# A change to a kernel

A Trainium2 kernel in Tile for eight cores. Each change is traced through the code before it is run; then its result is given, and at the end why.

## The inputs

From the reference program:

~~~python
D_MODEL = 1024
BATCH = 1
SEQ = 1024
DEPTH = 2
N_MIXERS = 4
BLOCK = 128
CONV_K = 4
ROPE_THETA = 10000.0
EPS = 1e-6
LN_EPS = 1e-5
DEEPNORM_ALPHA = (2 * DEPTH) ** 0.25
DEEPNORM_BETA = (8 * DEPTH) ** -0.25
GDN_HEADS = 8
GDN_DK = 128
GDN_DV = 128
GDN_CHUNK = 64
GDN_QK = GDN_HEADS * GDN_DK
GDN_V = GDN_HEADS * GDN_DV
GDN_CONV = 2 * GDN_QK + GDN_V
GDN_IN = GDN_CONV + GDN_V + 2 * GDN_HEADS
SWA_HEADS = 16
SWA_KV_HEADS = 2
SWA_HD = 64
SWA_WINDOW = 128
SWA_Q = SWA_HEADS * SWA_HD
SWA_KV = SWA_KV_HEADS * SWA_HD
SWA_IN = SWA_Q + 2 * SWA_KV + SWA_Q
FOX_HEADS = 16
FOX_HD = 64
FOX_W = FOX_HEADS * FOX_HD
FOX_IN = 4 * FOX_W + FOX_HEADS
MLSTM_HEADS = 8
MLSTM_DQK = 64
MLSTM_DV = 128
MLSTM_CHUNK = 64
MLSTM_QKW = MLSTM_HEADS * MLSTM_DQK
MLSTM_V = MLSTM_HEADS * MLSTM_DV
MLSTM_IN = 2 * MLSTM_QKW + 3 * MLSTM_V + 2 * MLSTM_HEADS
kernel_name = "hybrid_interleaved_gdn_swa_fox_mlstm"
~~~

The reference program's inputs, by name, type and shape, before any split over the cores:

~~~text
x: bfloat16 [1, 1024, 1024]
a_w_in: bfloat16 [1, 1024, 4112]
a_conv: bfloat16 [1, 4, 3072]
a_a_log: bfloat16 [1, 8]
a_dt_bias: bfloat16 [1, 8]
a_norm_g: bfloat16 [1, 128]
a_w_out: bfloat16 [1, 1024, 1024]
b_w_in: bfloat16 [1, 1024, 2304]
b_sinks: bfloat16 [1, 16]
b_w_out: bfloat16 [1, 1024, 1024]
c_w_in: bfloat16 [0, 1024, 4112]
c_f_bias: bfloat16 [0, 16]
c_q_norm: bfloat16 [0, 64]
c_k_norm: bfloat16 [0, 64]
c_w_out: bfloat16 [0, 1024, 1024]
d_w_in: bfloat16 [0, 1024, 4112]
d_conv: bfloat16 [0, 4, 1024]
d_gate_bias: bfloat16 [0, 16]
d_norm_g: bfloat16 [0, 128]
d_w_out: bfloat16 [0, 1024, 1024]
ln_g: bfloat16 [2, 1024]
ln_b: bfloat16 [2, 1024]
~~~

## The kernel

This version passes the check below.

~~~python
import numpy as np
import ml_dtypes
import concourse.bass as bass
from concourse import mybir
from concourse.libnrt import ArmIdentity
from concourse.kernels.custom_comms.operand import get_peer_info
BF = mybir.dt.bfloat16
F32 = mybir.dt.float32
ACT = mybir.ActivationFunctionType
ALU = mybir.AluOpType
AX = mybir.AxisListType
GROUPS = [list(range(8))]
PHYS = {ArmIdentity(k, n=128).logical: ArmIdentity(k, n=128).pa for k in range(128)}
ALPHA = float(4.0 ** 0.25)
EPS, LN_EPS = 1e-6, 1e-5
NEG = -1.0e30
def input_shard_spec():
    return {}
def _constants():
    p = np.arange(128)
    eye = np.eye(128)
    upper = (p[:, None] <= p[None, :]).astype(np.float64)
    strict_u = (p[:, None] < p[None, :]).astype(np.float64)
    lvl = []
    for l in range(7):
        s = 1 << l
        colblk = np.arange(64) // s
        lvl.append(((p[:, None] // (2 * s) == colblk[None, :]) & (p[:, None] % (2 * s) >= s)).astype(np.float64))
    rot = np.zeros((128, 128))
    for h in (0, 64):
        for d in range(32):
            rot[h + d + 32, h + d] = -1.0
            rot[h + d, h + d + 32] = 1.0
    ones = np.ones((128, 128))
    mats = [eye, upper, ones, strict_u, rot] + lvl
    cst = np.concatenate(mats, axis=1).astype(ml_dtypes.bfloat16)
    inv = 10000.0 ** (-np.arange(32, dtype=np.float32) / np.float32(32.0))
    pos = np.arange(1024, dtype=np.float32)
    ang = (pos[None, :] * np.tile(inv, 4).astype(np.float32)[:, None]).astype(np.float32)
    cs = np.stack([np.cos(ang), np.sin(ang)]).reshape(2, 128, 8, 128).transpose(2, 1, 0, 3)
    i = p[:, None]
    prev = np.where(p[None, :] > i, 0.0, NEG)
    cur = np.where(p[None, :] <= i, 0.0, NEG)
    mk = []
    for r in range(8):
        row = np.concatenate([np.full((128, 128), NEG) if r == 0 else prev, cur], axis=1)
        mk.append(np.concatenate([row, row], axis=1))
    cs = np.ascontiguousarray(cs.reshape(8, 128, 256)).astype(ml_dtypes.bfloat16)
    mk = np.stack(mk).astype(ml_dtypes.bfloat16)
    return cst, cs, mk
class Op:
    __slots__ = ("calls", "opts", "reads", "writes", "deps", "succ", "prio", "idx", "start", "end", "tiles", "lat", "key", "eng", "kind", "boost")
class Rec:
    POOL_OF = {"ps": 8}
    def __init__(self, nc, limits):
        self.nc, self.limits = nc, limits
        self.eng = dict(V=nc.vector, S=nc.scalar, P=nc.gpsimd, T=nc.tensor)
        self.ops = []
        self.t0 = 0.0
        self.arrive = []
        self.boost = 0.0
        self.noMerge = False
    @staticmethod
    def region(ap):
        t = ap.tensor
        size = 1
        for d in t.shape[1:]:
            size *= int(d)
        gran = 1 if size <= 64 else 16
        try:
            off = int(ap.offset)
            pats = [(int(a), int(b)) for a, b in list(ap.ap)[1:]]
        except Exception:
            return t, frozenset(range(0, (size + gran - 1) // gran))
        base = off % size
        idx = np.array([base])
        for st_, n_ in pats:
            if st_ == 0:
                continue
            idx = (idx[:, None] + np.arange(n_)[None, :] * st_).reshape(-1)
        return t, frozenset(np.unique(idx // gran).tolist())
    @staticmethod
    def is_ap(x):
        return hasattr(x, "tensor") and hasattr(x, "ap") and not hasattr(x, "mls")
    @staticmethod
    def psum(ap):
        return "PSUM" in str(ap.tensor.space) or ap.tensor.tag.startswith("ps_")
    @staticmethod
    def nfree(ap):
        n_ = 1
        for d in ap.shape[1:]:
            n_ *= int(d)
        return n_
    def cost(self, e, m, out, ins, kw):
        n_ = max([self.nfree(a) for a in ins + [out]])
        ps_ = any(self.psum(a) for a in ins + [out])
        slow = ps_ or any("float32" in str(a.dtype) for a in ins if self.nfree(a) > 1)
        if e == "T":
            return 0.006 + max(self.nfree(out), 56) * 0.00049
        if e == "V":
            if m in ("tensor_copy",):
                if ps_:
                    return 0.065 + n_ * (0.00052 if "bfloat16" in str(ins[0].dtype) else 0.00104)
                return 0.065 + n_ * 0.0003
            if m in ("tensor_reduce", "bn_stats", "reciprocal", "scalar_tensor_tensor") or slow:
                return 0.07 + n_ * 0.00104
            return 0.07 + n_ * 0.00052
        if e == "S":
            return 0.1 + n_ * 0.00078
        if m == "tensor_tensor" and kw.get("op", None) == ALU.pow:
            return 0.4 + 0.15 * n_
        if m == "tensor_copy" or m == "memset":
            return 0.06 + n_ * 0.0007
        if m == "tensor_tensor":
            return 0.08 + n_ * 0.002
        return 0.1 + n_ * 0.0038
    def add(self, opts, merge=False):
        calls = []
        reads, writes = {}, {}
        for e, m, args, kw in opts:
            names = list(args)
            out = kw.get("out", names[0] if names else None)
            ins = [a for a in list(args)[(0 if "out" in kw else 1):] if self.is_ap(a)]
            ins += [v for k_, v in kw.items() if k_ not in ("out", "accum_out") and self.is_ap(v)]
            outs_ = [out] + ([kw["accum_out"]] if kw.get("accum_out") is not None else [])
            if e == "T" and kw.get("start") is False:
                reads_extra = [out]
            else:
                reads_extra = []
            k2 = dict(kw)
            if m == "tensor_tensor" and len(args) > 3:
                k2["op"] = args[3]
            c = self.cost(e, m, out, ins, k2)
            calls.append((e, c, [(m, args, kw)]))
            if not reads and not writes:
                for a in ins + reads_extra:
                    t, r = self.region(a)
                    o_ = reads.setdefault(t.name, [t, set()])
                    o_[1].update(r)
                for a in outs_:
                    t, r = self.region(a)
                    o_ = writes.setdefault(t.name, [t, set()])
                    o_[1].update(r)
        kind = None
        for e, m, args, kw in opts:
            if e == "S" and m == "activation":
                kind = str(args[2] if len(args) > 2 else kw.get("func")).split(".")[-1]
        if merge and self.ops and not self.noMerge:
            last = self.ops[-1]
            if last.opts[0][0] == "T" and set(last.writes) == set(writes):
                e, c, cl = calls[0]
                le, lc, lcl = last.opts[0]
                last.opts[0] = (e, lc + c, lcl + cl)
                for nm, (t, r) in reads.items():
                    if nm in last.writes:
                        continue
                    last.reads.setdefault(nm, [t, set()])[1].update(r)
                for nm, (t, r) in writes.items():
                    last.writes[nm][1].update(r)
                return last
        return self.push(calls, reads, writes, kind)
    def push(self, calls, reads, writes, kind=None, lat=0.0):
        o = Op()
        o.opts, o.reads, o.writes, o.kind, o.lat = calls, reads, writes, kind, lat
        o.boost = self.boost
        o.idx = len(self.ops)
        self.ops.append(o)
        return o
    def custom(self, e, cost, fn, reads, writes, lat=0.0):
        rd, wr = {}, {}
        for src, dst in ((reads, rd), (writes, wr)):
            for a in src:
                t, r = self.region(a)
                dst.setdefault(t.name, [t, set()])[1].update(r)
        return self.push([(e, cost, [(None, fn, None)])], rd, wr, None, lat)
    def load(self, ap, t):
        o = self.custom("D", 0.0, None, [], [ap])
        o.start = t
        return o
    def run(self, start=0.0, verbose=False):
        ops = self.ops
        lastw, rds = {}, {}
        lns = [o for o in ops if o.kind == "Ln"]
        for o in ops:
            o.deps, o.succ = {}, []
            def dep(p, lat):
                if p is not o:
                    o.deps[p] = max(o.deps.get(p, 0.0), lat)
            for nm, (t, r) in o.reads.items():
                lw = lastw.get(nm, {})
                for b in r:
                    if b in lw:
                        dep(lw[b], 1.0)
            for nm, (t, r) in o.writes.items():
                lw = lastw.setdefault(nm, {})
                rr = rds.setdefault(nm, {})
                for b in r:
                    if b in lw:
                        dep(lw[b], 0.5)
                    for q in rr.get(b, ()):
                        dep(q, 0.5)
            for nm, (t, r) in o.reads.items():
                rr = rds.setdefault(nm, {})
                for b in r:
                    rr.setdefault(b, []).append(o)
            for nm, (t, r) in o.writes.items():
                for b in r:
                    lastw[nm][b] = o
                    rds[nm][b] = []
            if o.kind == "Tanh":
                for q in lns:
                    dep(q, 0.0)
        for o in ops:
            for p in o.deps:
                p.succ.append(o)
        def lat(p, o):
            if p.opts[0][0] == "T" and o.opts[0][0] == "T":
                return 0.0
            base = 0.16 if p.opts[0][0] != "T" else 0.22
            return base * (1.0 if o.deps[p] >= 0.5 else 0.0) + p.lat
        for o in reversed(ops):
            c = min(x[1] for x in o.opts)
            o.prio = c + max([s.prio + lat(o, s) for s in o.succ], default=0.0)
        users = {}
        for o in ops:
            o.tiles = []
            for d in (o.reads, o.writes):
                for nm, (t, r) in d.items():
                    tg = t.tag.rsplit("_", 2)[0] if t.tag not in self.limits else t.tag
                    for key in self.limits:
                        if t.source_name == key or tg == key or t.tag.startswith(key + "_"):
                            if nm not in [x[0] for x in o.tiles]:
                                o.tiles.append((nm, key))
                            users.setdefault(nm, set()).add(o.idx)
                            break
        left = {nm: len(u) for nm, u in users.items()}
        free = dict(self.limits)
        held = {}
        engs = {e: start for e in ("V", "S", "P", "T")}
        npred = {o: len(o.deps) for o in ops}
        ready = {}
        releases = []
        done_order = []
        pending = set(ops)
        def finish(o):
            pending.discard(o)
            done_order.append(o)
            for s in o.succ:
                npred[s] -= 1
                if npred[s] == 0:
                    ready[s] = max([q.end + lat(q, s) for q in s.deps] + [0.0])
            for nm, key in o.tiles:
                left[nm] -= 1
                held[nm] = max(held.get(nm, 0.0), o.end)
                if left[nm] == 0:
                    releases.append((held[nm] + 0.16, key))
        for o in ops:
            if npred[o] == 0:
                ready[o] = 0.0
        for o in list(ops):
            if o.opts[0][0] == "D":
                o.end = o.start
                ready.pop(o, None)
                finish(o)
        t = start
        got = set()
        while ready:
            best = None
            releases.sort()
            while releases and releases[0][0] <= t:
                free[releases.pop(0)[1]] += 1
            nxt = None
            for e in ("T", "V", "S", "P"):
                if engs[e] > t:
                    nxt = engs[e] if nxt is None else min(nxt, engs[e])
                    continue
                cand = None
                for o, rt in ready.items():
                    opt = next((x for x in o.opts if x[0] == e), None)
                    if opt is None:
                        continue
                    if rt > t:
                        nxt = rt if nxt is None else min(nxt, rt)
                        continue
                    need = {}
                    for nm, key in o.tiles:
                        if nm not in got:
                            need[key] = need.get(key, 0) + 1
                    if any(free[k_] < v for k_, v in need.items()):
                        continue
                    if any(max(engs[x[0]], t) + x[1] < t + opt[1] - 1e-9 for x in o.opts if x[0] != e):
                        continue
                    p_ = o.prio + o.boost
                    if cand is None or p_ > cand[0]:
                        cand = (p_, o, opt)
                if cand is not None:
                    best = (e, cand[1], cand[2])
                    break
            if best is None:
                if releases:
                    nxt = releases[0][0] if nxt is None else min(nxt, releases[0][0])
                if nxt is None or nxt <= t:
                    msg = [(sorted(o.writes)[:1], [k for _, k in o.tiles]) for o in ready]
                    raise RuntimeError(f"schedule stuck at {t} {free} {msg}")
                t = nxt
                continue
            e, o, opt = best
            ready.pop(o)
            for nm, key in o.tiles:
                if nm not in got:
                    got.add(nm)
                    free[key] -= 1
            o.eng, o.start, o.end = opt, t, t + opt[1]
            engs[e] = o.end
            finish(o)
        todo = sorted([o for o in ops if o.opts[0][0] != "D"], key=lambda o: (o.start, o.idx))
        end = max(o.end for o in todo)
        if verbose:
            print("SCHED end", round(end, 2), {e: round(sum(o.eng[1] for o in todo if o.eng[0] == e), 1) for e in "TVSP"})
        for o in todo:
            e, c, calls = o.eng
            for m, args, kw in calls:
                if m is None:
                    args()
                else:
                    getattr(self.eng[e], m)(*args, **kw)
        self.ops = []
        return end
class Eng:
    def __init__(self, rec, *names):
        self.rec, self.names = rec, names
    def __getattr__(self, m):
        def f(*args, **kw):
            e = self.names[0]
            return self.rec.add([(e, m, args, kw)], merge=(e == "T"))
        return f
class Any:
    def __init__(self, rec):
        self.rec = rec
    def copy(self, out, in_):
        return self.rec.add([("V", "tensor_copy", (out, in_), {}), ("S", "copy", (out, in_), {})])
    def scale(self, out, in_, s):
        return self.rec.add([("V", "tensor_scalar", (out, in_, s, None, ALU.mult), {}), ("S", "mul", (out, in_, s), {})])
    def affine(self, out, in_, scale, bias):
        return self.rec.add([
            ("V", "tensor_scalar", (out, in_, scale, bias, ALU.mult, ALU.add), {}),
            ("S", "activation", (out, in_, ACT.Identity), dict(bias=bias, scale=scale))])
    def tt(self, out, a, b, op):
        return self.rec.add([("V", "tensor_tensor", (out, a, b, op), {}), ("P", "tensor_tensor", (out, a, b, op), {})])
def kernel(tc, ins, outs):
    nc = tc.nc
    out = outs[0]
    cst_np, cs_np, mk_np = _constants()
    cst_d = nc.inline_tensor(cst_np, name="kcst")
    cs_d = nc.inline_tensor(cs_np, name="kcs")
    mk_d = nc.inline_tensor(mk_np, name="kmk")
    pid = nc.sync.partition_id()
    ppid = nc.gpsimd.partition_id()
    rec = Rec(nc, {"ps": 8, "tmpb": 8, "tmpf": 4})
    V, S, P, T, X = Eng(rec, "V"), Eng(rec, "S"), Eng(rec, "P"), Eng(rec, "T"), Any(rec)
    ENGS = {mybir.EngineType.PE, mybir.EngineType.Activation, mybir.EngineType.DVE, mybir.EngineType.Pool}
    pipe = [1.05]
    def ld(q, dst, s_, f=1.0):
        q.dma_start(dst, s_)
        pipe[0] += max(0.06, Rec.nfree(dst) * 256 / 330e3 * f)
        rec.load(dst, pipe[0] + 1.6)
    def issue(start=0.0):
        with tc.manual_schedule(engines=ENGS):
            return rec.run(start, verbose=True)
    with tc.sbuf_pool(name="sb", bufs=1) as sb, tc.psum_pool(name="ps", bufs=8) as pp:
        pool_a = tc.tile_pool(name="pa", bufs=1, side="right")
        pa = pool_a.__enter__()
        cur = [sb]
        def ps(shape=(128, 512), dt=F32):
            return pp.tile(list(shape), dt, tag="ps", name="pst")
        def tl(shape, dt, name):
            return cur[0].tile(list(shape), dt, name=name)
        def ta(shape, dt, name):
            return pa.tile(list(shape), dt, name=name)
        nc.scalar.preload_act_table_set("natural_log_exp_and_others")
        cst = tl((128, 1088), BF, "cst")
        x_all = ta((128, 8, 1024), BF, "x_all")
        wq = ta((128, 3, 8, 128), BF, "wqkv")
        wl = ta((128, 8, 16), BF, "wl")
        wz = ta((128, 8, 128), BF, "wz")
        w_in = ins["a_w_in"][0].rearrange("(k p) c -> p k c", p=128)
        xv = ins["x"][0].rearrange("(i p) c -> p i c", p=128)
        for i, n_ in ((0, 1), (1, 1), (2, 2)):
            ld(nc.sync, x_all[:, i:i + n_, :], xv[:, i:i + n_, :])
        ld(nc.scalar, cst[:, 0:384], cst_d[:, 0:384])
        convw = tl((12, 128), BF, "convw")
        hrow = tl((128, 2), BF, "hrow")
        ld(nc.sync, wl[:], w_in[:, :, 4096:4112], 4.5)
        ld(nc.sync, hrow[:, 0:1], ins["a_a_log"][0:1, bass.ds(pid, 1)].to_broadcast((128, 1)))
        ld(nc.sync, hrow[:, 1:2], ins["a_dt_bias"][0:1, bass.ds(pid, 1)].to_broadcast((128, 1)))
        ld(nc.sync, convw[:], ins["a_conv"][0].rearrange("j (s c) -> (j s) c", s=3)[:, bass.ds(pid * 128, 128)])
        ld(nc.sync, wq[:, 1], w_in[:, :, bass.ds(pid * 128 + 1024, 128)], 1.85)
        ld(nc.sync, x_all[:, 4:8, :], xv[:, 4:8, :])
        ld(nc.sync, cst[:, 384:1088], cst_d[:, 384:1088])
        for s in (0, 2):
            ld(nc.sync, wq[:, s], w_in[:, :, bass.ds(pid * 128 + s * 1024, 128)], 1.85)
        ld(nc.sync, wz[:], w_in[:, :, bass.ds(pid * 128 + 3072, 128)], 1.85)
        ng = tl((128, 128), BF, "ng")
        ld(nc.sync, ng[:], ins["a_norm_g"][0:1, :].to_broadcast((128, 128)))
        gb8 = tl((16, 128), BF, "gb8")
        ld(nc.sync, gb8[0:8, :], ins["ln_g"][0].rearrange("(k p) -> k p", p=128))
        ld(nc.sync, gb8[8:16, :], ins["ln_b"][0].rearrange("(k p) -> k p", p=128))
        wo0 = tl((128, 8, 1024), BF, "wo0")
        ld(nc.sync, wo0[:], ins["a_w_out"][0].rearrange("(k p) c -> p k c", p=128))
        x_own = tl((128, 1024), BF, "x_own")
        ld(nc.sync, x_own[:], ins["x"][0][bass.ds(pid * 128, 128), :])
        grow = [tl((128, 1024), BF, f"grow{l}") for l in range(2)]
        brow = [tl((128, 1024), BF, f"brow{l}") for l in range(2)]
        wb = tl((128, 8, 2304), BF, "wb")
        wbv = ins["b_w_in"][0].rearrange("(k p) c -> p k c", p=128)
        ld(nc.sync, wb[:, :, 1024:1280], wbv[:, :, 1024:1280])
        ld(nc.sync, wb[:, :, 0:1024], wbv[:, :, 0:1024])
        cs = tl((128, 2, 128), BF, "cs")
        ld(nc.sync, cs[:], cs_d[bass.ds(pid, 1)].rearrange("o p (t f) -> (o p) t f", t=2))
        maskb = tl((128, 512), BF, "maskb")
        ld(nc.sync, maskb[:], mk_d[bass.ds(pid, 1)].rearrange("o p f -> (o p) f"))
        sink = tl((128, 16), BF, "sink")
        ld(nc.sync, sink[:], ins["b_sinks"][0:1, :].to_broadcast((128, 16)))
        for l in range(2):
            ld(nc.sync, grow[l][:], ins["ln_g"][l:l + 1, :].to_broadcast((128, 1024)))
            ld(nc.sync, brow[l][:], ins["ln_b"][l:l + 1, :].to_broadcast((128, 1024)))
        ld(nc.sync, wb[:, :, 1280:2304], wbv[:, :, 1280:2304])
        eye, upper, ones, su, rot = [cst[:, i * 128:(i + 1) * 128] for i in range(5)]
        def lmask(l):
            return cst[:, 640 + l * 64:704 + l * 64]
        def b4(m, n=4):
            return m.unsqueeze(1).to_broadcast((128, n, 128))
        def col(v, n=4, f=128):
            return v.unsqueeze(2).to_broadcast((v.shape[0], n, f))
        mhalf = tl((128, 16), F32, "mhalf")
        P.memset(mhalf[:], -0.5)
        xT = ta((128, 8, 1024), BF, "xT")
        raw = [ta((128, 1027), BF, f"raw{s}") for s in range(3)]
        for s in range(3):
            P.memset(raw[s][:, 0:3], 0.0)
        gz = tl((128, 8, 128), BF, "gz")
        og = tl((128, 8, 128), BF, "og")
        wl2 = tl((128, 8, 2), BF, "wl2")
        for e in range(2):
            P.tensor_copy(wl2[:, :, e:e + 1], wl[:, :, bass.ds(ppid + e * 8, 1)])
        dtb = tl((128, 1), F32, "dtb")
        nega = tl((128, 1), F32, "nega")
        P.tensor_copy(dtb[:], hrow[:, 1:2])
        S.activation(nega[:], hrow[:, 0:1], ACT.Exp)
        P.tensor_scalar(nega[:], nega[:], -1.0, None, ALU.mult)
        cw = tl((128, 12), BF, "cw")
        diag = tl((128, 12, 128), BF, "diag")
        gb = tl((128, 16), F32, "gb")
        wkd = tl((128, 8, 2, 2, 64), BF, "wkd")
        ngh = tl((128, 128), BF, "ngh")
        st = dict(S=None, S32=None)
        pool_l0 = tc.tile_pool(name="pl0", bufs=1)
        p0 = pool_l0.__enter__()
        cur[0] = p0
        class Half:
            pass
        H = [Half(), Half()]
        for h in range(2):
            H[h].h, H[h].t0 = h, h * 512
        def n(z, s):
            return p0.tile([128, 4, 128], BF, name=f"{s}_{z.h}")
        def tmp(z, s):
            return p0.tile([128, 4, 128], BF, name=f"{s}_{z.h}", tag="tmpb", bufs=8)
        def tmpf(z, s):
            return p0.tile([128, 4, 128], F32, name=f"{s}_{z.h}", tag="tmpf", bufs=4)
        def small(z, s, dt=F32, w=4):
            return p0.tile([128, w], dt, name=f"{s}_{z.h}")
        def head(z):
            h = z.h
            for c in range(4):
                i = h * 4 + c
                tp = ps((128, 8, 128), BF)
                for k in range(8):
                    T.transpose(tp[:, k, :], x_all[:, i, k * 128:(k + 1) * 128], eye)
                dst = xT[:, :, i * 128:(i + 1) * 128]
                X.copy(dst[:, 0:4], tp[:, 0:4])
                X.copy(dst[:, 4:8], tp[:, 4:8])
            lp = ps((128, 4, 2))
            for c in range(4):
                i = h * 4 + c
                for k in range(8):
                    T.matmul(lp[:, c, :], lhsT=xT[:, k, i * 128:(i + 1) * 128], rhs=wl2[:, k, :], start=(k == 0), stop=(k == 7))
            al, bl = small(z, "al"), small(z, "bl")
            V.tensor_scalar(al[:], lp[:, :, 1], dtb[:], None, ALU.add)
            V.tensor_copy(bl[:], lp[:, :, 0])
            aa = small(z, "aa")
            V.scalar_tensor_tensor(aa[:], al[:], -1.0, al[:], ALU.mult, ALU.min)
            S.activation(aa[:], aa[:], ACT.Exp)
            S.activation(aa[:], aa[:], ACT.Ln, bias=1.0)
            g = small(z, "g")
            V.scalar_tensor_tensor(g[:], al[:], 0.0, aa[:], ALU.max, ALU.add)
            V.tensor_scalar(g[:], g[:], nega[:], None, ALU.mult)
            z.ghl = p0.tile([128, 2, 4], BF, name=f"ghl_{h}")
            V.tensor_copy(z.ghl[:, 0, :], g[:])
            V.tensor_tensor(z.ghl[:, 1, :], g[:], z.ghl[:, 0, :], ALU.subtract)
            beta = small(z, "beta")
            S.activation(beta[:], bl[:], ACT.Exp, scale=-1.0)
            V.tensor_scalar(beta[:], beta[:], 1.0, None, ALU.add)
            V.reciprocal(beta[:], beta[:])
            z.betab = small(z, "betab", BF)
            V.tensor_copy(z.betab[:], beta[:])
            z.nbeta, z.hbeta = small(z, "nbeta", BF), small(z, "hbeta", BF)
            V.tensor_scalar(z.nbeta[:], z.betab[:], -1.0, None, ALU.mult)
            V.tensor_scalar(z.hbeta[:], z.betab[:], 0.5, None, ALU.mult)
            cp = ps((128, 8))
            for m, lhs in ((0, upper), (1, ones)):
                for q in range(2):
                    T.matmul(cp[:, m * 4:m * 4 + 4], lhsT=lhs, rhs=z.ghl[:, q, :], start=(q == 0), stop=(q == 1))
            z.gc = small(z, "gc", w=8)
            V.tensor_copy(z.gc[:], cp[:])
            ex = p0.tile([128, 3, 4], F32, name=f"ex_{h}")
            V.tensor_tensor(ex[:, 2, :], z.gc[:, 4:8], z.gc[:, 0:4], ALU.subtract)
            S.activation(ex[:, 0:2, :].rearrange("p a b -> p (a b)"), z.gc[:], ACT.Exp)
            S.activation(ex[:, 2, :], ex[:, 2, :], ACT.Exp)
            z.egc, z.egl, z.ekd = ex[:, 0, :], ex[:, 1, :], ex[:, 2, :]
            z.bek = small(z, "bek")
            V.tensor_tensor(z.bek[:], z.betab[:], z.egc, ALU.mult)
        def decay(z):
            gcb = ps((128, 4, 128))
            for c in range(4):
                for q in range(2):
                    T.matmul(gcb[:, c, :], lhsT=z.ghl[:, q, c:c + 1].to_broadcast((128, 128)), rhs=upper, start=(q == 0), stop=(q == 1))
            bp = ps((128, 4, 128))
            for c in range(4):
                T.matmul(bp[:, c, :], lhsT=z.nbeta[:, c:c + 1].to_broadcast((128, 128)), rhs=eye, start=True, stop=True)
            D = tmpf(z, "D")
            V.tensor_tensor(D[:], gcb[:], col(z.gc[:, 0:4]), ALU.subtract)
            S.activation(D[:], D[:], ACT.Abs)
            Db = n(z, "Db")
            S.activation(Db[:], D[:], ACT.Exp, scale=-1.0)
            z.WT, z.WU = n(z, "WT"), n(z, "WU")
            V.tensor_tensor(z.WU[:], Db[:], bp[:], ALU.mult)
            X.tt(z.WU[:], z.WU[:], b4(su), ALU.mult)
            X.tt(z.WT[:], Db[:], b4(upper), ALU.mult)
        def proj(z, s):
            t0 = z.t0
            rp = ps()
            for k in range(8):
                T.matmul(rp[:], lhsT=wq[:, s, k, :], rhs=xT[:, k, t0:t0 + 512], start=(k == 0), stop=(k == 7))
            X.copy(raw[s][:, 3 + t0:3 + t0 + 512], rp[:])
            cvp = ps((128, 4, 128))
            for c in range(4):
                o = t0 + c * 128
                for j in range(4):
                    T.matmul(cvp[:, c, :], lhsT=raw[s][:, o + j:o + j + 128], rhs=diag[:, s * 4 + j, :], start=(j == 0), stop=(j == 3))
            th = tmp(z, f"th{s}")
            S.activation(th[:], cvp[:], ACT.Tanh, scale=0.5)
            a = n(z, f"act{s}")
            V.scalar_tensor_tensor(a[:], th[:], 1.0, cvp[:], ALU.add, ALU.mult)
            if s == 2:
                X.tt(z.uwr[:, :, 0, :], a[:], col(z.hbeta[:]), ALU.mult)
                return
            sq = tmp(z, f"sq{s}")
            X.tt(sq[:], a[:], a[:], ALU.mult)
            ss = small(z, f"ss{s}")
            V.tensor_reduce(ss[:], sq[:], AX.X, ALU.add)
            sc = 1.0 if s == 1 else 128.0
            V.tensor_scalar(ss[:], ss[:], sc, 4.0 * EPS * sc, ALU.mult, ALU.add)
            rn = small(z, f"rn{s}")
            P.tensor_tensor(rn[:], ss[:], mhalf[:, 0:4], ALU.pow)
            b_ = tmp(z, f"nb{s}")
            X.tt(b_[:], a[:], col(rn[:]), ALU.mult)
            t_ = n(z, f"nT{s}")
            tp = ps((128, 4, 128), BF)
            for c in range(4):
                T.transpose(tp[:, c, :], b_[:, c, :], eye)
            if s == 1:
                X.copy(t_[:], tp[:])
                z.kT = t_
                z.uwr = p0.tile([128, 4, 2, 128], BF, name=f"uwr_{z.h}")
                z.kd = n(z, "kd")
                X.tt(z.uwr[:, :, 1, :], b_[:], col(z.bek[:]), ALU.mult)
                X.tt(z.kd[:], b_[:], col(z.ekd), ALU.mult)
            else:
                X.copy(t_[:], tp[:])
                z.qT = t_
                z.qd = n(z, "qd")
                X.tt(z.qd[:], b_[:], col(z.egc), ALU.mult)
        def gates_z(z):
            zp = ps((128, 4, 128))
            for c in range(4):
                i = z.h * 4 + c
                for k in range(8):
                    T.matmul(zp[:, c, :], lhsT=xT[:, k, i * 128:(i + 1) * 128], rhs=wz[:, k, :], start=(k == 0), stop=(k == 7))
            th = tmp(z, "thz")
            S.activation(th[:], zp[:], ACT.Tanh, scale=0.5)
            zs = tmp(z, "zs")
            V.scalar_tensor_tensor(zs[:], th[:], 1.0, zp[:], ALU.add, ALU.mult)
            X.tt(gz[:, z.h * 4:z.h * 4 + 4, :], zs[:], b4(ngh[:]), ALU.mult)
        def qk(z):
            qp = ps((128, 4, 128))
            for c in range(4):
                T.matmul(qp[:, c, :], lhsT=z.kT[:, c, :], rhs=z.qT[:, c, :], start=True, stop=True)
            z.QK = n(z, "QK")
            V.tensor_tensor(z.QK[:], qp[:], z.WT[:], ALU.mult)
        cnt = [0]
        def mm4(pairs):
            p = ps((128, 4, 128))
            for c in range(4):
                for q, (a, b) in enumerate(pairs):
                    T.matmul(p[:, c, :], lhsT=a[:, c, :] if a is not None else eye, rhs=b[:, c, :], start=(q == 0), stop=(q == len(pairs) - 1))
            return p
        def first(t, l):
            return t[:].rearrange("p c (b two s) -> p c b two s", two=2, s=1 << l)[:, :, :, 0, :]
        def second(t, l):
            return t[:].rearrange("p c (b two s) -> p c b two s", two=2, s=1 << l)[:, :, :, 1, :]
        def comp(t, l):
            return t.rearrange("p c (b s) -> p c b s", s=1 << l)
        def inv_setup(z):
            z.Xm, z.Y = n(z, "Xm"), n(z, "Ym")
            P.tensor_copy(z.Xm[:], b4(eye))
            P.tensor_copy(z.Y[:], b4(eye))
            z.W = [n(z, f"W{l}") for l in range(7)]
            for l in range(7):
                P.memset(z.W[l][:], 0.0)
        def inverse(z):
            gp = ps((128, 4, 128))
            for c in range(4):
                T.matmul(gp[:, c, :], lhsT=z.kT[:, c, :], rhs=z.kT[:, c, :], start=True, stop=True)
            NT = n(z, "NT")
            V.tensor_tensor(NT[:], gp[:], z.WU[:], ALU.mult)
            for l in range(7):
                s = 1 << l
                W = z.W[l]
                wp = ps((128, 4, 64))
                for c in range(4):
                    T.matmul(wp[:, c, :], lhsT=NT[:, c, :], rhs=first(z.Xm, l)[:, c], start=True, stop=True)
                if l < 5:
                    V.tensor_tensor(first(W, l), comp(wp[:], l), comp(lmask(l).unsqueeze(1).to_broadcast((128, 4, 64)), l), ALU.mult)
                else:
                    for b in range(64 // s):
                        r = slice((2 * b + 1) * s, (2 * b + 2) * s)
                        X.copy(W[r, :, 2 * b * s:2 * b * s + s], wp[r, :, b * s:b * s + s])
                if l < 6:
                    xp = ps((128, 4, 64))
                    for c in range(4):
                        T.matmul(xp[:, c, :], lhsT=z.Y[:, c, :], rhs=first(W, l)[:, c], start=True, stop=True)
                yp = ps((128, 4, 64))
                for c in range(4):
                    T.matmul(yp[:, c, :], lhsT=W[:, c, :], rhs=second(z.Y, l)[:, c], start=True, stop=True)
                if l < 6:
                    V.tensor_tensor(first(z.Xm, l), first(z.Xm, l), comp(xp[:], l), ALU.add)
                V.tensor_tensor(second(z.Y, l), second(z.Y, l), comp(yp[:], l), ALU.add)
        def uw(z):
            u, nw = n(z, "u"), n(z, "nw")
            for pair in range(2):
                up = ps((128, 2, 2, 128))
                for c in range(2):
                    cc = pair * 2 + c
                    T.matmul(up[:, c].rearrange("p a b -> p (a b)"), lhsT=z.Y[:, cc, :], rhs=z.uwr[:, cc].rearrange("p a b -> p (a b)"), start=True, stop=True)
                X.copy(u[:, pair * 2:pair * 2 + 2, :], up[:, :, 0, :])
                X.scale(nw[:, pair * 2:pair * 2 + 2, :], up[:, :, 1, :], -1.0)
            At, Gt = n(z, "At"), n(z, "Gt")
            ap = mm4([(nw, z.kd)])
            X.copy(At[:], ap[:])
            gq = ps((128, 4, 128))
            for c in range(4):
                T.matmul(gq[:, c, :], lhsT=z.qd[:, c, :], rhs=eye, start=True, stop=False)
                T.matmul(gq[:, c, :], lhsT=nw[:, c, :], rhs=z.QK[:, c, :], start=False, stop=True)
            X.copy(Gt[:], gq[:])
            z.u, z.At, z.Gt = u, At, Gt
        Sbs = [tl((128, 128), BF, f"Sb{i}") for i in range(3)]
        S32s = [tl((128, 128), F32, f"S32{i}") for i in range(3)]
        osqs = [tl((128, 128), BF, f"osq{i}") for i in range(2)]
        ots = [tl((128, 128), BF, f"ot{i}") for i in range(3)]
        def scan(z):
            for c in range(4):
                i = z.h * 4 + c
                if i < 7:
                    sp = ps((128, 128))
                    T.matmul(sp[:], lhsT=z.kd[:, c, :], rhs=z.u[:, c, :], start=True, stop=(i == 0))
                    if i > 0:
                        T.matmul(sp[:], lhsT=z.At[:, c, :], rhs=st["S"][:], start=False, stop=True)
                    Sb, S32 = Sbs[i % 3], S32s[i % 3]
                    if i == 0:
                        V.tensor_copy(Sb[:], sp[:])
                        V.tensor_copy(S32[:], sp[:])
                    else:
                        V.scalar_tensor_tensor(Sb[:], st["S32"][:], z.egl[:, c:c + 1], sp[:], ALU.mult, ALU.add)
                        V.scalar_tensor_tensor(S32[:], st["S32"][:], z.egl[:, c:c + 1], sp[:], ALU.mult, ALU.add)
                op = ps((128, 128))
                T.matmul(op[:], lhsT=z.QK[:, c, :], rhs=z.u[:, c, :], start=True, stop=(i == 0))
                if i > 0:
                    T.matmul(op[:], lhsT=z.Gt[:, c, :], rhs=st["S"][:], start=False, stop=True)
                if i < 7:
                    st["S"], st["S32"] = Sb, S32
                osq = osqs[i % 2]
                os_ = tl((128, 1), F32, f"os{i}")
                S.activation(osq[:], op[:], ACT.Square, accum_out=os_[:])
                P.tensor_scalar(os_[:], os_[:], 1.0 / 128.0, EPS, ALU.mult, ALU.add)
                P.tensor_tensor(os_[:], os_[:], mhalf[:, 0:1], ALU.pow)
                ot = ots[i % 3]
                V.scalar_tensor_tensor(ot[:], op[:], os_[:], gz[:, i, :], ALU.mult, ALU.mult)
                tp = ps((128, 128), BF)
                T.transpose(tp[:], ot[:], eye)
                X.copy(og[:, i, :], tp[:])
        head(H[0])
        cwp = ps((128, 16), BF)
        T.transpose(cwp[:, 0:12], convw[:], eye[0:12, 0:12])
        V.tensor_copy(cw[:], cwp[:, 0:12])
        for s in (1, 0, 2):
            X.tt(diag[:, s * 4:s * 4 + 4, :], b4(eye), col(cw[:].rearrange("p (j s) -> p s j", s=3)[:, s, :]), ALU.mult)
        head(H[1])
        proj(H[0], 1)
        proj(H[1], 1)
        decay(H[0])
        decay(H[1])
        P.tensor_scalar(ngh[:], ng[:], 0.5, None, ALU.mult)
        for h in range(2):
            inv_setup(H[h])
        for h in range(2):
            inverse(H[h])
        for h in range(2):
            proj(H[h], 0)
            proj(H[h], 2)
            qk(H[h])
            gates_z(H[h])
        uw(H[0])
        scan(H[0])
        uw(H[1])
        scan(H[1])
        for g in range(2):
            for e in range(2):
                P.tensor_copy(wkd[:, :, g, e, :], wb[:, :, 1024 + g * 64:1088 + g * 64])
        gbp = ps((128, 16), BF)
        T.transpose(gbp[:], gb8[:], eye[0:16, 0:16])
        V.tensor_copy(gb[:], gbp[:])
        t_end = issue()
        pool_l0.__exit__(None, None, None)
        pool_a.__exit__(None, None, None)
        pool_b = tc.tile_pool(name="pb", bufs=1, side="right", reuse_waits="tile")
        pb = pool_b.__enter__()
        wo1 = pb.tile([128, 8, 1024], BF, name="wo1")
        nc.sync.dma_start(wo1[:], ins["b_w_out"][0].rearrange("(k p) c -> p k c", p=128))
        gat = pb.tile([128, 8, 1024], BF, name="gat")
        pool_l1 = tc.tile_pool(name="pl1", bufs=1, reuse_waits="tile")
        cur[0] = pool_l1.__enter__()
        oR = tl((128, 8, 128), BF, "oR")
        kvb = tl((128, 2, 3, 128), BF, "kvb")
        nc.gpsimd.memset(gat[:], 0.0)
        xch = tc.collective(replica_groups=GROUPS, shared_outs=[oR[:], kvb[:, 0], gat[:]], sems=9)
        cc = xch.__enter__()
        inc = cc.remote_dma_broadcast_einops(oR[:], og[:], remote_sem=cc.sems[0], rearrange="R p S f -> S p R f")
        cc.wait_inc(cc.sems[0], inc, acquire=[oR[:]])
        def outproj_ln(lhs, wo, resid, scale, l):
            r = tl((128, 2, 512), F32, f"r{l}")
            stats = tl((128, 2, 6), F32, f"stats{l}")
            for b in range(2):
                yp = ps()
                for k in range(8):
                    T.matmul(yp[:], lhsT=lhs[:, k, :], rhs=wo[:, k, b * 512:(b + 1) * 512], start=(k == 0), stop=(k == 7))
                V.scalar_tensor_tensor(r[:, b, :], resid[:, b * 512:(b + 1) * 512], scale, yp[:], ALU.mult, ALU.add)
                V.bn_stats(stats[:, b, :], r[:, b, :])
            mv = tl((128, 2), F32, f"mv{l}")
            V.bn_aggr(mv[:], stats[:].rearrange("p a b -> p (a b)"))
            rs = tl((128, 1), F32, f"rs{l}")
            V.tensor_scalar(rs[:], mv[:, 1:2], LN_EPS, None, ALU.add)
            P.tensor_tensor(rs[:], rs[:], mhalf[:, 0:1], ALU.pow)
            nb = tl((128, 1), F32, f"nb{l}")
            V.tensor_scalar(nb[:], mv[:, 0:1], rs[:], -1.0, ALU.mult, ALU.mult)
            return r, nb, rs
        r0, nb0, rs0 = outproj_ln(oR, wo0, x_own, ALPHA, 0)
        xh = tl((128, 1024), BF, "xh")
        x1T = tl((128, 8, 128), BF, "x1T")
        for b in range(4):
            X.affine(xh[:, b * 256:(b + 1) * 256], r0[:].rearrange("p a b -> p (a b)")[:, b * 256:(b + 1) * 256], rs0[:], nb0[:])
            tp = ps((128, 2, 128), BF)
            for k in range(2):
                T.transpose(tp[:, k, :], xh[:, (b * 2 + k) * 128:(b * 2 + k + 1) * 128], eye)
            for k in range(2):
                kk = b * 2 + k
                X.affine(x1T[:, kk, :], tp[:, k, :], gb[:, kk:kk + 1], gb[:, 8 + kk:9 + kk])
        x1 = tl((128, 1024), F32, "x1")
        P.tensor_tensor(x1[:], xh[:], grow[0][:], ALU.mult)
        P.tensor_tensor(x1[:], x1[:], brow[0][:], ALU.add)
        kvx = kvb[:, 1]
        kp = ps((128, 3, 128))
        for g in range(2):
            for k in range(8):
                T.matmul(kp[:, g, :], lhsT=wkd[:, k, g].rearrange("p a b -> p (a b)"), rhs=x1T[:, k, :], start=(k == 0), stop=(k == 7))
        for k in range(8):
            T.matmul(kp[:, 2, :], lhsT=x1T[:, k, :], rhs=wb[:, k, 1152:1280], start=(k == 0), stop=(k == 7))
        X.scale(kvx[:, 2, :], kp[:, 2, :], 0.5)
        def rope(psrc, width, dst, scale, nm):
            t = tl((128, width, 128), BF, f"rp_{nm}")
            X.scale(t[:], psrc, scale)
            rp = ps((128, width, 128))
            T.matmul(rp[:].rearrange("p a b -> p (a b)"), lhsT=rot, rhs=t[:].rearrange("p a b -> p (a b)"), start=True, stop=True)
            a = tl((128, width, 128), BF, f"ra_{nm}")
            b = tl((128, width, 128), BF, f"rb_{nm}")
            X.tt(a[:], t[:], b4(cs[:, 0, :], width), ALU.mult)
            V.tensor_tensor(b[:], rp[:], b4(cs[:, 1, :], width), ALU.mult)
            X.tt(dst, a[:], b[:], ALU.add)
        rope(kp[:, 0:2, :], 2, kvx[:, 0:2, :], 1.0, "k")
        def share():
            for arm in tc.SwitchCoreId([mybir.EngineType.Pool], n=128):
                me, base = arm.logical % 8, arm.logical - arm.logical % 8
                to = get_peer_info(arm.pa, PHYS[base + (me + 1) % 8])
                cc.remote_dma(kvb[:, 0], kvb[:, 1], remote_sem=cc.sems[1], pid=to.peer_pid, routing_id=to.peer_routing_id, dma_engine_mask=to.peer_dma_mask)
                hop = get_peer_info(PHYS[base + (me + 7) % 8], arm.pa)
                cc.wait_inc(cc.sems[1], hop.peer_dma_mask.bit_count(), acquire=[kvb[:, 0]])
        rec.custom("P", 0.5, share, [kvx], [kvb[:, 0]], lat=2.5)
        qT1 = [tl((128, 2, 128), BF, f"qT1_{b}") for b in range(4)]
        sz = tl((128, 8, 128), BF, "sz")
        for b in range(4):
            qp = ps((128, 2, 128))
            for j in range(2):
                jj = b * 2 + j
                for k in range(8):
                    T.matmul(qp[:, j, :], lhsT=wb[:, k, jj * 128:(jj + 1) * 128], rhs=x1T[:, k, :], start=(k == 0), stop=(k == 7))
            rope(qp[:], 2, qT1[b][:], 0.125, f"q{b}")
        for b in range(4):
            zp = ps((128, 2, 128))
            for j in range(2):
                jj = b * 2 + j
                for k in range(8):
                    T.matmul(zp[:, j, :], lhsT=wb[:, k, 1280 + jj * 128:1280 + (jj + 1) * 128], rhs=x1T[:, k, :], start=(k == 0), stop=(k == 7))
            th = tl((128, 2, 128), BF, f"th{b}")
            S.activation(th[:], zp[:], ACT.Tanh, scale=0.5)
            V.scalar_tensor_tensor(sz[:, b * 2:b * 2 + 2, :], th[:], 1.0, zp[:], ALU.add, ALU.mult)
        ogT = tl((128, 8, 128), BF, "ogT")
        nsink = tl((128, 16), F32, "nsink")
        P.tensor_scalar(nsink[:], sink[:], -1.0, None, ALU.mult)
        for grp in range(4):
            g = grp // 2
            sps = [ps((128, 2, 256)) for _ in range(2)]
            mx = tl((128, 4), F32, f"mx{grp}")
            for e in range(2):
                po = e * 64
                T.matmul(sps[e][:].rearrange("p a b -> p (a b)"), lhsT=eye, rhs=maskb[:], start=True, stop=True)
                for q in range(2):
                    T.matmul(sps[e][:, q, :], lhsT=qT1[grp][po:po + 64, q, :], rhs=kvb[po:po + 64, :, g, :], start=False, stop=True, skip_group_check=True)
                V.tensor_reduce(mx[:].rearrange("p (q e) -> p e q", e=2)[:, e, :], sps[e][:], AX.X, ALU.max, negate=True)
            nm = tl((128, 4), F32, f"nm{grp}")
            V.tensor_tensor(nm[:], mx[:], nsink[:, grp * 4:grp * 4 + 4], ALU.min)
            dn = tl((128, 4), F32, f"dn{grp}")
            V.tensor_tensor(dn[:], sink[:, grp * 4:grp * 4 + 4], nm[:], ALU.add)
            S.activation(dn[:], dn[:], ACT.Exp)
            pe = tl((128, 4, 256), BF, f"pe{grp}")
            sm = tl((128, 4), F32, f"sm{grp}")
            for q in range(2):
                for e in range(2):
                    j = q * 2 + e
                    S.activation(pe[:, j, :], sps[e][:, q, :], ACT.Exp, bias=nm[:, j:j + 1], accum_out=sm[:, j:j + 1])
            V.tensor_tensor(dn[:], dn[:], sm[:], ALU.add)
            V.reciprocal(dn[:], dn[:])
            for j in range(4):
                V.tensor_scalar(pe[:, j, :], pe[:, j, :], dn[:, j:j + 1], None, ALU.mult)
            pT = tl((128, 4, 2, 128), BF, f"pT{grp}")
            tp = ps((128, 4, 2, 128), BF)
            for j in range(4):
                for kk in range(2):
                    T.transpose(tp[:, j, kk, :], pe[:, j, kk * 128:(kk + 1) * 128], eye)
            for q in range(2):
                X.copy(pT[:, q * 2:q * 2 + 2], tp[:, q * 2:q * 2 + 2])
            op = ps((128, 2, 128))
            for j in range(4):
                po = (j % 2) * 64
                for kk in range(2):
                    T.matmul(op[po:po + 64, j // 2, :], lhsT=kvb[:, kk, 2, g * 64:(g + 1) * 64], rhs=pT[:, j, kk, :], start=(kk == 0), stop=(kk == 1))
            V.tensor_tensor(ogT[:, grp * 2:grp * 2 + 2, :], op[:], sz[:, grp * 2:grp * 2 + 2, :], ALU.mult)
        r1, nb1, rs1 = outproj_ln(ogT, wo1, x1, ALPHA, 1)
        fin = tl((128, 1024), BF, "fin")
        t1 = tl((128, 4, 256), BF, "t1")
        for b in range(4):
            cs_ = slice(b * 256, (b + 1) * 256)
            X.affine(t1[:, b, :], r1[:].rearrange("p a b -> p (a b)")[:, cs_], rs1[:], nb1[:])
            X.tt(t1[:, b, :], t1[:, b, :], grow[1][:, cs_], ALU.mult)
            X.tt(fin[:, cs_], t1[:, b, :], brow[1][:, cs_], ALU.add)
        issue()
        for arm in tc.SwitchCoreId([mybir.EngineType.Pool], n=128):
            me, base = arm.logical % 8, arm.logical - arm.logical % 8
            if me:
                to = get_peer_info(arm.pa, PHYS[base])
                cc.remote_dma(gat[:, me, :], fin[:], remote_sem=cc.sems[me + 1], pid=to.peer_pid, routing_id=to.peer_routing_id, dma_engine_mask=to.peer_dma_mask)
            else:
                for r in range(1, 8):
                    hop = get_peer_info(PHYS[base + r], arm.pa)
                    cc.wait_inc(cc.sems[r + 1], hop.peer_dma_mask.bit_count(), acquire=[gat[:, r, :]])
        xch.__exit__(None, None, None)
        nc.sync.dma_start(out[0][0:128, :], fin[:])
        for r in range(1, 8):
            nc.sync.dma_start(out[0][r * 128:(r + 1) * 128, :], gat[:, r, :])
        pool_l1.__exit__(None, None, None)
        pool_b.__exit__(None, None, None)
~~~

## The check

Each version is built for the chip and then run in the instruction-level simulator with its race detector on. The run must end, and the outputs must be finite and agree with the reference within bounds. A version can fail by a data race, a semaphore race, a deadlock, NaN or inf, wrong values, a read of memory that it has not written, or a refusal by the build. The simulator fills memory that was never written with NaN and refuses most reads of bytes that still belong to an earlier tile. Tile gives a tile its slot at its first write; tiles of one tag take their slots in the order in which the code first writes them, while other ready work may be reordered; a deadlock over slots is found when the kernel is built.

## Change 1, to the kernel above

~~~diff
--- before.py
+++ after.py
@@ -315,10 +315,14 @@
             finish(o)
         todo = sorted([o for o in ops if o.opts[0][0] != "D"], key=lambda o: (o.start, o.idx))
         end = max(o.end for o in todo)
+        print("CRIT", max(o.prio for o in ops))
         if verbose:
             print("SCHED end", round(end, 2), {e: round(sum(o.eng[1] for o in todo if o.eng[0] == e), 1) for e in "TVSP"})
         for o in todo:
             e, c, calls = o.eng
+            nm0 = next(iter(o.writes.values()))[0].source_name if o.writes else "?"
+            slackless = o.prio
+            print("OPD", e, len(calls), round(o.start, 3), round(o.end, 3), calls[0][0], nm0, round(o.prio, 2))
             for m, args, kw in calls:
                 if m is None:
                     args()
@@ -742,7 +746,6 @@
         cur[0] = pool_l1.__enter__()
         oR = tl((128, 8, 128), BF, "oR")
         kvb = tl((128, 2, 3, 128), BF, "kvb")
-        nc.gpsimd.memset(gat[:], 0.0)
         xch = tc.collective(replica_groups=GROUPS, shared_outs=[oR[:], kvb[:, 0], gat[:]], sems=9)
         cc = xch.__enter__()
         inc = cc.remote_dma_broadcast_einops(oR[:], og[:], remote_sem=cc.sems[0], rearrange="R p S f -> S p R f")
@@ -873,18 +876,17 @@
             X.tt(t1[:, b, :], t1[:, b, :], grow[1][:, cs_], ALU.mult)
             X.tt(fin[:, cs_], t1[:, b, :], brow[1][:, cs_], ALU.add)
         issue()
-        for arm in tc.SwitchCoreId([mybir.EngineType.Pool], n=128):
+        for arm in tc.SwitchCoreId([mybir.EngineType.Pool, mybir.EngineType.SP], n=128):
             me, base = arm.logical % 8, arm.logical - arm.logical % 8
             if me:
                 to = get_peer_info(arm.pa, PHYS[base])
                 cc.remote_dma(gat[:, me, :], fin[:], remote_sem=cc.sems[me + 1], pid=to.peer_pid, routing_id=to.peer_routing_id, dma_engine_mask=to.peer_dma_mask)
             else:
+                nc.sync.dma_start(out[0][0:128, :], fin[:])
                 for r in range(1, 8):
                     hop = get_peer_info(PHYS[base + r], arm.pa)
                     cc.wait_inc(cc.sems[r + 1], hop.peer_dma_mask.bit_count(), acquire=[gat[:, r, :]])
+                    nc.sync.dma_start(out[0][r * 128:(r + 1) * 128, :], gat[:, r, :])
         xch.__exit__(None, None, None)
-        nc.sync.dma_start(out[0][0:128, :], fin[:])
-        for r in range(1, 8):
-            nc.sync.dma_start(out[0][r * 128:(r + 1) * 128, :], gat[:, r, :])
         pool_l1.__exit__(None, None, None)
         pool_b.__exit__(None, None, None)
~~~

### Trace

1. The hunks in order.
 - `Rec.run`: adds `print("CRIT", ...)`, and one `print("OPD", ...)` per scheduled op. It touches no buffer.
 - Second layer: removes `nc.gpsimd.memset(gat[:], 0.0)`. `gat` is [128, 8, 1024] bf16 in `pool_b`.
 - Last switch: the engine list gains SP. The eight DMAs to `out` move from after `xch.__exit__` into the `me == 0` arm. Semaphores `cc.sems[2..8]`, `fin`, `gat` and `out` are involved.

2. Could the prints raise? `o.prio` is set for every op in `for o in reversed(ops)`, D ops included. `todo` leaves D ops out, so `e, c, calls = o.eng` is defined for each op. `source_name` is already evaluated for each tensor by `t.source_name == key`. `calls[0][0]` is None for `share`, which prints. `slackless` and `nm0` are only locals. Neither `todo` nor the issue loop is altered, so both schedules stay the same.

3. Who writes `gat` before its first read now? Per row on core 0:
 - r = 1: core 1 executes `cc.remote_dma(gat[:, me, :], fin[:], remote_sem=cc.sems[me + 1]...)` with me = 1 and sems[2]. Core 0 waits on `cc.sems[r + 1]` = sems[2] and acquires `gat[:, 1, :]`.
 - r = 4: core 4 uses sems[5]; core 0 waits on sems[5].
 - r = 7: core 7 uses sems[8]; core 0 waits on sems[8], the last of the nine.
 Each wait precedes the DMA of the same row in the arm. Row 0 of `gat` is never written, and it is never read: rows 0..127 of `out` come from `fin`.

4. Do cores 1 to 7 read unwritten `gat`? Previously every core ran the seven output DMAs, so the memset supplied defined bytes there. Now `out[0][r * 128:(r + 1) * 128, :]` is copied only in the `else` arm. In the other arms `gat` is only a remote destination name. Removal of the memset and of those reads goes together, so this closes.

5. Does `gat` still get a slot and a safe start? Its first write was the memset. Now it is first named in `shared_outs=[oR[:], kvb[:, 0], gat[:]]`. `oR` is in the same position: allocated, then listed, with no local write before its broadcast. How the collective claims a slot is not in the printed lines. The bytes overlap old `pool_a` tiles such as `x_all` and `xT`. Could a peer's `fin` land there while core 0 still reads them? A peer's `fin` depends on its `oR`, hence on core 0's broadcast of `og`. Core 0's `gz` feeds `og`, and the xT projections feed `gz`, `kT`, `qT` and `uwr`. The last head's `og[:, 7, :]` depends on those of both halves, so the old xT reads precede the sent `og`; x_all is consumed into xT.

6. Is SP ordered after the arrivals? `cc.wait_inc(..., acquire=[gat[:, r, :]])` makes the acquired region a tracked access, and `nc.sync.dma_start(out..., gat[:, r, :])` then reads that region. If the wait sits on Pool, Tile places the Pool-to-SP semaphore; both engines are listed in the switch, so both enter the same arm. `fin` is written by V, S or P ops in `issue()`, before the switch, and read by the SP copy and the Pool sends as readers only. No writer follows.

7. Can the arms deadlock? Senders wait for nothing that core 0 does in this switch. Core 0's SP copies wait only on seven arrivals, each from an independent sender. There is no cycle. Arms already differ in DMA and wait counts in the Pool version; SP adds DMAs in one arm, and the builder's joining of counts is unseen.

8. Are the operands legal? An SP DMA from SBUF to DRAM of [128, 1024] bf16 is plain, and the Trainium skill's DMA page puts plain copies on HWDGE via SP or ACT. There is no cast or transpose. Eight row blocks cover 0..1023 once, so there is no overlapping write.

9. Is `out` undefined on cores 1 to 7? Yes: nothing writes it there now. In the starting version those cores wrote their own `fin` into rows 0..127 and zeros below, which is not the reference, yet it passed. The compared output must therefore be core 0's; a finiteness test on every core would be the remaining exposure.

10. Weighing: no printed line yields a race, stale read or cycle. The riskiest new access is SP's read of `gat[:, r, :]` with the memset gone; `cc.wait_inc(... acquire=[gat[:, r, :]])` directly before it closes it. Residual risk lies in the two-engine switch and the unwritten outputs on the other cores. The forecast is a pass.

Verdict before the run: it passes the check (chance of passing: 73 in 100).

### Result

The version passed the check.

## Why change 1 passed

A near version read memory that it had not written, or went out of bounds:

~~~text
concourse.bass_interp.WorkerFailure: Worker process crashed during simulation: 2 (exit code 1), 3 (exit code 1), 4 (exit code 1), 5 (exit code 1), 6 (exit code 1), 7 (exit code 1), 8 (exit code 1)
Worker 2 raised RuntimeError: Attempt to read data for sbuf tensor gat_1321 (id: 164) accessed memory that's potentially conflicting with
- xT_157 (line 383, id: 26)
(The other workers' errors are in this exception's `raised`, and on stderr.)
~~~

From that version to this one:

~~~diff
--- before.py
+++ after.py
@@ -877,5 +877,5 @@
             X.tt(fin[:, cs_], t1[:, b, :], brow[1][:, cs_], ALU.add)
         issue()
-        for arm in tc.SwitchCoreId([mybir.EngineType.Pool], n=128):
+        for arm in tc.SwitchCoreId([mybir.EngineType.Pool, mybir.EngineType.SP], n=128):
             me, base = arm.logical % 8, arm.logical - arm.logical % 8
             if me:
@@ -883,11 +883,10 @@
                 cc.remote_dma(gat[:, me, :], fin[:], remote_sem=cc.sems[me + 1], pid=to.peer_pid, routing_id=to.peer_routing_id, dma_engine_mask=to.peer_dma_mask)
             else:
+                nc.sync.dma_start(out[0][0:128, :], fin[:])
                 for r in range(1, 8):
                     hop = get_peer_info(PHYS[base + r], arm.pa)
                     cc.wait_inc(cc.sems[r + 1], hop.peer_dma_mask.bit_count(), acquire=[gat[:, r, :]])
+                    nc.sync.dma_start(out[0][r * 128:(r + 1) * 128, :], gat[:, r, :])
         xch.__exit__(None, None, None)
-        nc.sync.dma_start(out[0][0:128, :], fin[:])
-        for r in range(1, 8):
-            nc.sync.dma_start(out[0][r * 128:(r + 1) * 128, :], gat[:, r, :])
         pool_l1.__exit__(None, None, None)
         pool_b.__exit__(None, None, None)
~~~

The riskiest part is deleting `nc.gpsimd.memset(gat[:], 0.0)`. Every core allocates `gat`, but in the last switch peers send only to `PHYS[base]`, rows 1 to 7. On the seven other cores nothing writes `gat` after the deletion.

The near version lacked the memset and still ran `nc.sync.dma_start(out[0][r * 128:(r + 1) * 128, :], gat[:, r, :])` after the join, on all eight cores. Seven workers crashed. Worker 2's message says its read of `gat` may conflict with `xT`, an earlier tile of the closed right-hand pool. The seven are likely the cores with `me != 0`.

In this version the copies stand in the `else` arm, with SP added to the switch so that they can be issued there. Only the core with `me == 0` reads `gat`, and it received all seven rows.

What orders those reads is `acquire=[gat[:, r, :]]`. By default, `wait_inc` executes nothing; the later SP read of row r waits for the count of `cc.sems[r + 1]`. Row 0 is not read, because rows 0 to 127 of `out` come from `fin`. The rule on stale bytes comes from the check and the message. The simulator's pass settles nothing about the chip.

The trace in hindsight. Step 4 decided it: the memset and the reads on seven cores disappear together. Three statements are false. Step 5 says "The last head's `og[:, 7, :]` depends on those of both halves"; index 7 is the last chunk of 128 rows, not a head, and it uses no `gz` or `qT` of the first half, which feed only `og[:, 0:4, :]`. Its conclusion still holds, because the broadcast reads the whole of `og`. Step 5's overlap of `gat` with `x_all` is not shown either: the message names only `xT`. Step 6 says `fin` is "written by V, S or P ops"; its writer is `X.tt`, which offers only V and P. Step 7 says "Core 0's SP copies wait only on seven arrivals"; there are eight copies, seven waiting on arrivals and the first on the writes of `fin`. Step 6's "If the wait sits on Pool" was a guess: the wait belongs to the SP read itself. Steps 5 and 7 rested on unprinted builder behaviour, the slot claim and the joining of arms. The result settles these for the simulator, and shows that step 9's unwritten `out` on the other cores is accepted.

To carry over. When a clearing memset of a gather buffer is removed, check on every core, not only the receiver, that each remaining read lies in the arm whose core received those rows and names a region in `acquire=`.
